# Two layers of four-way attention mixing and a PEER expert feed-forward

A Trainium2 kernel in raw Bass, and a series of changes to it. Each change is traced through the code, then its result is given.

The Sync queue streams weight chunks in pairs into `raw`; ScalarE copies each into `head` as F32R, VectorE subtracts to get `rest`, and the PE multiplies both against activations split the same way into `act_head` and `act_rest`. In the feed-forward VectorE routes 16 units while ScalarE applies Gelu to the first 64 of 128 expert tiles in `acts`, 64 tiles to a half. Gates are built for four tokens at a time, 64 groups to a half, in two slots `b`: VectorE's `make_hot` fills `hot1` and rows 0 and 1 of `hot2`, ScalarE's `hot_second` fills rows 2 and 3, the PE multiplies them into `work[2 + b]`, and `apply_gates` scales the tiles. Each `Count` is a semaphore whose target is `l * per + first + n`. `hot_ready`, `hot_act`, `gate_out` and `gate_used` order one group against the next.

## The inputs

The reference program's inputs, by name, type and shape:

~~~text
x: float32 [1, 256, 1024]
norm_mix: float32 [2, 1024]
w_in: float32 [2, 1024, 2980]
b_forget: float32 [2, 4]
norm_cq: float32 [2, 256]
norm_ckv: float32 [2, 128]
w_uq: float32 [2, 256, 384]
w_ukv: float32 [2, 128, 512]
head_gain: float32 [2, 1024]
w_out: float32 [2, 1024, 1024]
norm_ffn: float32 [2, 1024]
w_query: float32 [2, 1024, 2048]
sub_keys: float32 [2, 8, 2, 128, 128]
expert_u: float32 [2, 16384, 1024]
expert_v: float32 [2, 16384, 1024]
norm_final: float32 [1024]
~~~

## The kernel

This version passes the check below. Parts that the changes do not touch are left out, as marked.

~~~python
from contextlib import ExitStack
import numpy as np
import concourse.bass as bass
from concourse import mybir
F32 = mybir.dt.float32
F32R = mybir.dt.float32r
U32 = mybir.dt.uint32
ACT = mybir.ActivationFunctionType
ALU = mybir.AluOpType
AX_X = mybir.AxisListType.X
P = 128
D_MODEL = 1024
SEQ = 256
DEPTH = 2
HEADS = 4
HEAD_DIM = 64
GROUP_WIDTH = HEADS * HEAD_DIM
MLA_Q_RANK = 256
MLA_KV_RANK = 128
MLA_ROPE = 32
MLA_QK = HEAD_DIM + MLA_ROPE
PEER_HEADS = 8
PEER_KEYS = 128
TOPK = 16
EPS = 1e-6
ROPE_BASE = 10000.0
SCALE = HEAD_DIM ** -0.5
SCALE_MLA = MLA_QK ** -0.5
T = SEQ // P
KT = D_MODEL // P
CHUNK = KT * P
E_TILES = PEER_KEYS
HALF = E_TILES // 2
C_WIDE1, C_TALL, C_WIDE2, C_OUT, C_QUERY, C_U = 0, 8, 16, 24, 32, 48
C_V = C_U + E_TILES
CHUNKS = C_V + E_TILES
PAIRS = CHUNKS // 2
BLK = 3 * P
FV, SV, CQ, CKV, KR, FF = 0, 256, 512, 768, 896, 928
NEG_BIG = -1e30
NEG_OUT = -3.0e38
ACT_STEPS, DVE_STEPS, ROUTE_STEPS = 12, 41, 16
G_MIX, G_HEAD, G_FFN, G_CQ, G_CKV, G_BF, GAINS = 0, 8, 16, 24, 26, 27, 31
W_UQ, W_UKV, W_KEYS, SMALL = 0, 768, 1280, 1280 + 16 * PEER_KEYS
# ... lines 45 to 60 left out
    def rope(dim):
        inv = ROPE_BASE ** (-np.arange(0, dim, 2, dtype=np.float32) / dim)
        ang = (pos[:, None] * inv[None, :]).astype(np.float32)
        cos, sin = np.cos(ang), np.sin(ang)
        table = np.stack([np.concatenate([cos, cos], 1), np.concatenate([-sin, sin], 1)])
        return table.reshape(2, T, P, dim).transpose(2, 0, 1, 3).reshape(P, -1)
# ... lines 67 to 74 left out
MIXER_CONSTS = [("tri_ge", P), ("tri_le", P), ("ones", P), ("decay", HEADS * BLK), ("causal", BLK),
                ("strict", BLK), ("rope64", 2 * T * HEAD_DIM), ("rope32", 2 * T * MLA_ROPE), ("pick", HEADS)]
MIXER_CONST_COLS = sum(n for _, n in MIXER_CONSTS)
def hybrid_ret_fox_sb_mla_peer(nc, x, stream, gains, small, mixer_consts, fixed_consts, gain_final, out):
    with ExitStack() as ctx:
        def sb(name, shape, dt=F32):
            return ctx.enter_context(nc.sbuf_tensor(name, shape, dt))
        class Count:
            def __init__(self, name, per, first=0):
                self.sem, self.per, self.first = ctx.enter_context(nc.semaphore(name)), per, first
            def at(self, l, n):
                return l * self.per + (self.first + n)
        raw = sb("raw", [P, 4, CHUNK])
        head = sb("head", [P, 2, CHUNK], F32R)
        rest = sb("rest", [P, 2, CHUNK], F32R)
        xs = sb("xs", [P, T, D_MODEL])
        arena = sb("arena", [P, E_TILES * SEQ])
        gain = sb("gain", [P, GAINS])
        fixed = sb("fixed", [P, 2 * P])
        ident, iota = fixed[:, 0:P], fixed[:, P:2 * P]
        picked = sb("picked", [P, 3, T, PEER_HEADS * TOPK])
        ss = sb("ss", [P, 2, T])
        css = sb("css", [P, 2, 2, T])
        hss = sb("hss", [P, 2, 32])
        gs = sb("gs", [P, 2, T, PEER_HEADS])
        picked_t = sb("picked_t", [P, 4, SEQ])
        hot_gap = sb("hot_gap", [P, 2, 2, P])
        hot1 = sb("hot1", [P, 2, 4, HALF])
        hot2 = sb("hot2", [P, 2, 4, P])
        top_v = sb("top_v", [P, 2, TOPK])
        top_i = sb("top_i", [P, 2, TOPK], U32)
        top_f = sb("top_f", [P, 2, TOPK])
        left = sb("left", [P, 2, P])
        cand = sb("cand", [P, TOPK * TOPK])
        stage = sb("stage", [P, 2, P])
        best_v = sb("best_v", [P, TOPK])
        best_i = sb("best_i", [P, TOPK], U32)
        rank_i = sb("rank_i", [P, 2, TOPK], U32)
        rank_f = sb("rank_f", [P, 2, TOPK])
        match = sb("match", [P, 2, TOPK * TOPK])
        with nc.sbuf_tensor("act_head", [P, KT, SEQ], F32R) as act_head, \
                nc.sbuf_tensor("act_rest", [P, KT, SEQ], F32R) as act_rest:
            pass
        w_head = sb("w_head", [P, 2, SEQ], F32R)
        w_rest = sb("w_rest", [P, 2, SEQ], F32R)
        used = [0]
        def carve(n):
            used[0] += n
            assert used[0] <= E_TILES * SEQ, used[0]
            return arena[:, used[0] - n:used[0]]
        xn = carve(T * D_MODEL).rearrange("p (t d) -> p t d", t=T)
        wt = [carve(HEADS * BLK).rearrange("p (h n) -> p h n", h=HEADS) for _ in range(4)]
        consts = carve(MIXER_CONST_COLS)
        at, c = 0, {}
        for name, n in MIXER_CONSTS:
            c[name] = consts[:, at:at + n]
# ... lines 131 to 165 left out
        assert 16 * SEQ <= 4 * HEADS * BLK
        acts = arena[:, 0:E_TILES * SEQ].rearrange("p (i s) -> p i s", s=SEQ)
        SCORE_SLOT = E_TILES - T * PEER_HEADS
        def scores(unit):
            return arena[:, bass.ds((unit + SCORE_SLOT) * SEQ, SEQ)]
        acc = [ctx.enter_context(nc.psum_tensor(f"acc{i}", [P, 512], F32)) for i in range(4)]
        work = [ctx.enter_context(nc.psum_tensor(f"work{i}", [P, 512], F32)) for i in range(4)]
# ... lines 173 to 177 left out
        TALLS = 4 + 8 + E_TILES // 2
# ... lines 179 to 229 left out
        hstd_ready = Count("hstd_ready", 1)
        score_out = Count("score_out", 8)
        score_in = Count("score_in", 8)
        UNITS = T * PEER_HEADS
        unit_done = Count("unit_done", UNITS, 1)
        gate_exp = Count("gate_exp", 1)
        gates_done = Count("gates_done", 1)
        picked_turned = Count("picked_turned", 1)
        picked_t_in = Count("picked_t_in", 1)
        staged = Count("staged", UNITS)
        GROUPS = 2 * SEQ // 4
        hot_ready = Count("hot_ready", GROUPS)
        hot_act = Count("hot_act", GROUPS)
        gap_ready = Count("gap_ready", GROUPS)
        gate_out = Count("gate_out", GROUPS)
        gate_used = Count("gate_used", GROUPS, 2)
        w_head_in = Count("w_head_in", E_TILES)
        w_rest_in = Count("w_rest_in", E_TILES, 2)
        out_done = Count("out_done", 0)
        act_step = Count("act_step", ACT_STEPS)
        dve_step = Count("dve_step", DVE_STEPS)
        route_step = Count("route_step", UNITS * ROUTE_STEPS)
        class Steps:
            def __init__(self, eng, count, l):
                self.eng, self.count, self.l, self.n = eng, count, l, 0
            def __call__(self, ins):
                ins.then_inc(self.count.sem, 1)
                self.n += 1
                self.eng.wait_ge(self.count.sem, self.count.at(self.l, self.n))
        passed = ctx.enter_context(nc.semaphore("passed"))
        def after_register_wait(eng):
            eng.sem_inc(passed, 1)
        block = ctx.enter_context(nc.Block())
        @block.sync
        def _(sp):
            def load(pair, slot):
                sp.dma_start(raw[:, 2 * slot:2 * slot + 2, :], stream[pair]).then_inc(raw_in[slot].sem, 16)
            load(0, 0)
            load(1, 1)
            with sp.Fori(1, DEPTH * PAIRS // 2) as k:
                for slot in range(2):
                    sp.wait_ge(rest_in.sem, 4 * k + (2 * slot + rest_in.first - 2))
                    load(2 * k + slot, slot)
            for slot in range(2):
                sp.wait_ge(raw_in[slot].sem, 16 * DEPTH * PAIRS // 2)
        @block.gpsimd
        def _(pool):
            pool.dma_start(fixed[:], fixed_consts).then_inc(fixed_in.sem, 16)
            pool.dma_start(xs[:], x).then_inc(x_in.sem, 16)
            with pool.Fori(0, DEPTH) as l:
                pool.wait_ge(x_ready.sem, x_ready.at(l, 0))
                pool.dma_start(gain[:], gains[l]).then_inc(small_in.sem, 16)
                pool.dma_start(smalls, small[l]).then_inc(small_in.sem, 16)
                pool.dma_start(consts, mixer_consts).then_inc(small_in.sem, 16)
            pool.wait_ge(x_ready.sem, DEPTH + 1)
            pool.dma_start(arena[:, 0:D_MODEL], gain_final.to_broadcast([P, D_MODEL])).then_inc(fixed_in.sem, 16)
        @block.tensor
        def _(pe):
# ... lines 288 to 300 left out
                        mm(o, w, act_head[:, kt, :], start=(kt == 0), stop=False)
                        ins = mm(o, w, act_rest[:, kt, :], start=False, stop=False)
                    ins.then_inc(head_free.sem, 1)
                    if between:
                        between(j)
                    pe.wait_ge(rest_in.sem, rest_in.at(l, c0 + (j + 1)))
                    for kt in range(KT):
                        ins = mm(o, rest[:, s, kt * P:(kt + 1) * P], act_head[:, kt, :],
                                 start=False, stop=(kt == KT - 1))
                    ins.then_inc(chunk_done.sem, 1)
            def gates_of(l, n, b):
                pe.wait_ge(hot_ready.sem, hot_ready.at(l, n + 1))
                pe.wait_ge(hot_act.sem, hot_act.at(l, n + 1))
                pe.wait_ge(gate_used.sem, gate_used.at(l, n - 1))
                for q in range(4):
                    ins = mm(work[2 + b][:, q * HALF:(q + 1) * HALF], hot2[:, b, q, :], hot1[:, b, q, :],
                             start=True, stop=True)
                ins.then_inc(gate_out.sem, 1)
            def wide_chunk(l, cj, s, a_head, a_rest, first, last, between=None):
                pe.wait_ge(head_in.sem, head_in.at(l, cj + 1))
                for t in range(T):
                    for n in range(2):
                        mm(acc[2 * t + n][:], a_head(t), head[:, s, n * 512:(n + 1) * 512], start=first, stop=False)
                for t in range(T):
                    for n in range(2):
# ... lines 326 to 330 left out
                for t in range(T):
                    for n in range(2):
                        ins = mm(acc[2 * t + n][:], a_head(t), rest[:, s, n * 512:(n + 1) * 512], start=False, stop=last)
                ins.then_inc(chunk_done.sem, 1)
            def wide(l, c0):
                for kt in range(KT):
                    wide_chunk(l, c0 + kt, kt % 2, lambda t: act_head[:, kt, t * P:(t + 1) * P],
                               lambda t: act_rest[:, kt, t * P:(t + 1) * P], kt == 0, kt == KT - 1)
            def turn(l, use):
                pe.wait_ge(xn_ready.sem, xn_ready.at(l, use + 1))
                for kt in range(KT):
                    for t in range(T):
                        ins = pe.transpose(work[kt // 2][:, (kt % 2) * SEQ + t * P:(kt % 2) * SEQ + (t + 1) * P],
                                           xn[:, t, kt * P:(kt + 1) * P], ident)
                    if kt % 2:
                        ins.then_inc(turned.sem, 1)
                pe.wait_ge(act_rest_in.sem, act_rest_in.at(l, 4 * use + 4))
            def keys_by_queries(o, k_t, q_t):
                mm(o[:, 0:SEQ], k_t[:, 0:P], q_t, start=True, stop=True)
                return mm(o[:, SEQ:BLK], k_t[:, P:SEQ], q_t[:, P:SEQ], start=True, stop=True)
            def weighted(g, w, v):
                for h in range(HEADS):
                    o = acc[g][:, h * HEAD_DIM:(h + 1) * HEAD_DIM]
                    mm(o, w[:, h, 0:P], v(0, h), start=True, stop=True)
                    o = acc[g][:, GROUP_WIDTH + h * HEAD_DIM:GROUP_WIDTH + (h + 1) * HEAD_DIM]
                    mm(o, w[:, h, P:SEQ], v(0, h), start=True, stop=False)
                    ins = mm(o, w[:, h, SEQ:BLK], v(1, h), start=False, stop=True)
                ins.then_inc(o_out.sem, 1)
            def rows(h):
                return slice((h % 2) * HEAD_DIM, (h % 2 + 1) * HEAD_DIM)
            with pe.Fori(0, DEPTH) as l:
                pe.wait_ge(x_ready.sem, x_ready.at(l, 0))
# ... lines 363 to 432 left out
                def turn_weights(base):
                    for h in range(HEADS):
                        pe.wait_ge(soft_exp.sem, soft_exp.at(l, base + h + 1))
                        for j in range(3):
                            ins = pe.transpose(work[h][:, j * P:(j + 1) * P], soft[:, h, j * P:(j + 1) * P], ident)
                        ins.then_inc(soft_turned.sem, 1)
# ... lines 439 to 476 left out
                ins.then_inc(picked_turned.sem, 1)
                pe.wait_ge(picked_t_in.sem, picked_t_in.at(l, 1))
                after_register_wait(pe)
                with pe.Fori(0, HALF // 4) as u:
                    tall_block(l, C_U + HALF + u * 4, 12 + HALF // 2 + u * 2,
                               lambda j: gates_of(l, 4 * u + j, j % 2))
                def v_block(i0, first, last, with_gates):
                    for j in range(4):
                        pe.wait_ge(w_head_in.sem, w_head_in.at(l, i0 + (j + 1)))
                        pe.wait_ge(w_rest_in.sem, w_rest_in.at(l, i0 + (j + 1)))
                        wide_chunk(l, C_V + i0 + j, j % 2, lambda t: w_head[:, j % 2, t * P:(t + 1) * P],
                                   lambda t: w_rest[:, j % 2, t * P:(t + 1) * P], first and j == 0, last and j == 3,
                                   (lambda: gates_of(l, GROUPS // 2 + i0 + j, j % 2)) if with_gates else None)
# ... lines 490 to 496 left out
        def _(act):
            act.sem_inc(bank_free.sem, 2)
            def split_head(l, cj, slot, raw_slot):
                act.wait_ge(raw_in[raw_slot // 2].sem, raw_in[raw_slot // 2].at(l, 4 * (cj + (4 - raw_slot))))
                act.wait_ge(head_free.sem, head_free.at(l, cj - 1))
                act.wait_ge(rest_in.sem, rest_in.at(l, cj - 1))
                nc.scalar.copy(head[:, slot, :], raw[:, raw_slot, :]).then_inc(head_in.sem, 1)
            def ahead(l, c0, n, j0=0):
                for j in range(j0, j0 + n):
                    split_head(l, c0 + (j + 2), j % 2, (j + 2) % 4)
            def std(l, use, step):
                for t in range(T):
                    step(nc.scalar.activation(scratch, xs[:, t, :], ACT.Square, accum_out=ss[:, 0, t:t + 1]))
                nc.scalar.activation(ss[:, 1, :], ss[:, 0, :], ACT.Sqrt, scale=1.0 / D_MODEL, bias=eps)\
                    .then_inc(std_ready.sem, 1)
            def act_heads(l, use, g0):
                for b in range(4):
                    act.wait_ge(turned.sem, turned.at(l, 4 * use + b + 1))
                    for kt in (2 * b, 2 * b + 1):
                        ins = nc.scalar.activation(act_head[:, kt, :], work[b][:, (kt % 2) * SEQ:(kt % 2 + 1) * SEQ],
                                                   ACT.Copy, scale=gain[:, g0 + kt:g0 + kt + 1])
                    ins.then_inc(act_head_in.sem, 1)
            def weights_exp(l, base, n, scale):
                for h in range(HEADS):
                    act.wait_ge(soft_max.sem, soft_max.at(l, base + h + 1))
                    nc.scalar.activation(soft[:, h, 0:P], soft[:, h, 0:P], ACT.Exp, scale=scale,
                                         bias=mx[:, 2 * n + 1, 0, h:h + 1], accum_out=dn[:, 2 * n, 0, h:h + 1])
                    nc.scalar.activation(soft[:, h, P:BLK], soft[:, h, P:BLK], ACT.Exp, scale=scale,
                                         bias=mx[:, 2 * n + 1, 1, h:h + 1], accum_out=dn[:, 2 * n, 1, h:h + 1])\
                        .then_inc(soft_exp.sem, 1)
            def weights_t(l, base, dst):
                for h in range(HEADS):
                    act.wait_ge(soft_turned.sem, soft_turned.at(l, base + h + 1))
                    nc.scalar.copy(dst[:, h, :], work[h][:, 0:BLK]).then_inc(soft_t_ready.sem, 1)
            eps = EPS
            with act.Fori(0, DEPTH) as l:
# ... lines 533 to 569 left out
                for h in range(HEADS):
                    act.wait_ge(sc_out.sem, sc_out.at(l, h + 1))
                    nc.scalar.activation(zs[:, h, :], work[h][:, 0:BLK], ACT.Copy, scale=SCALE).then_inc(zs_ready.sem, 1)
                act.wait_ge(ff_ready.sem, ff_ready.at(l, 1))
                step(nc.scalar.activation(lf[:, 1, :, :], lf[:, 0, :, :], ACT.Abs))
                step(nc.scalar.activation(lf[:, 1, :, :], lf[:, 1, :, :], ACT.Exp, scale=-1.0))
                nc.scalar.activation(lf[:, 1, :, :], lf[:, 1, :, :], ACT.Ln, bias=1.0).then_inc(ffl_ready.sem, 1)
                act.wait_ge(c_turned.sem, c_turned.at(l, 1))
                for j in range(3):
                    ins = nc.scalar.activation(c_t[:, j, :], acc[2 + j // 2][:, (j % 2) * SEQ:(j % 2 + 1) * SEQ], ACT.Copy,
                                               scale=gain[:, G_CQ + j:G_CQ + j + 1])
                ins.then_inc(c_t_ready.sem, 1)
                act.wait_ge(zs_ready.sem, zs_ready.at(l, HEADS))
                step(nc.scalar.activation(za[:, :, :], zs[:, :, :], ACT.Abs))
                step(nc.scalar.activation(za[:, :, :], za[:, :, :], ACT.Exp, scale=-1.0))
                nc.scalar.activation(za[:, :, :], za[:, :, :], ACT.Ln, bias=1.0).then_inc(lc_ready.sem, 1)
                act.wait_ge(mla_out.sem, mla_out.at(l, 1))
                act.wait_ge(krot_ready.sem, krot_ready.at(l, 1))
# ... lines 588 to 606 left out
                act.wait_ge(hss_ready.sem, hss_ready.at(l, 1))
                nc.scalar.activation(hss[:, 1, :], hss[:, 0, :], ACT.Sqrt, scale=1.0 / HEAD_DIM, bias=eps)\
                    .then_inc(hstd_ready.sem, 1)
                act_heads(l, 1, G_HEAD)
                ahead(l, C_OUT, 8)
                act.wait_ge(x_mid.sem, x_mid.at(l, 1))
                std(l, 1, step)
                act_heads(l, 2, G_FFN)
                with act.Fori(0, 4) as k:
                    for b in range(2):
                        ahead(l, C_QUERY + k * 4, 2, 2 * b)
                        act.wait_ge(chunk_done.sem, chunk_done.at(l, C_QUERY + k * 4 + (2 * b + 2)))
                        nc.scalar.copy(query_t[:, bass.ds(k * 4 + 2 * b, 2), :],
                                       work[b][:].rearrange("p (j s) -> p j s", s=SEQ)).then_inc(bank_free.sem, 1)
                for t in range(T):
                    for m4 in range(4):
                        act.wait_ge(score_out.sem, score_out.at(l, 4 * t + m4 + 1))
                        at = (SCORE_SLOT + t * PEER_HEADS + 2 * m4) * SEQ
                        nc.scalar.copy(arena[:, at:at + 512], work[m4][:]).then_inc(score_in.sem, 1)
                nc.scalar.preload_act_table(ACT.Gelu)
                def hot_second(half, g, b):
                    n = half * (GROUPS // 2) + g
                    act.wait_ge(gate_used.sem, gate_used.at(l, n - 1))
                    tok = [bass.ds(4 * g + q, 1) if not isinstance(g, int) else slice(4 * g + q, 4 * g + q + 1)
                           for q in (2, 3)]
                    for q in range(2):
                        ins = nc.scalar.activation(hot_gap[:, b, q, :], iota, ACT.Square, scale=-1.0,
                                                   bias=picked_t[:, 1, tok[q]])
                    ins.then_inc(gap_ready.sem, 1)
                    act.wait_ge(gap_ready.sem, gap_ready.at(l, n + 1))
                    for q in range(2):
                        ins = nc.scalar.activation(hot2[:, b, 2 + q, :], hot_gap[:, b, q, :], ACT.Relu,
                                                   scale=picked_t[:, 3, tok[q]], bias=picked_t[:, 2, tok[q]])
                    ins.then_inc(hot_act.sem, 1)
                def activations(i0, g0=None):
                    if g0 is not None:
                        hot_second(0, g0, 0)
                    for b in range(2):
                        for j in (2 * b, 2 * b + 1):
                            ahead(l, C_U + i0, 1, j)
                            if g0 is not None and j < 3:
                                hot_second(0, g0 + (j + 1), (j + 1) % 2)
                        act.wait_ge(chunk_done.sem, chunk_done.at(l, C_U + i0 + (2 * b + 2)))
                        nc.scalar.activation(acts[:, bass.ds(i0 + 2 * b, 2), :],
                                             work[b][:].rearrange("p (j s) -> p j s", s=SEQ), ACT.Gelu)\
                            .then_inc(bank_free.sem, 1)
                with act.Fori(0, UNITS) as u:
                    act.wait_ge(unit_done.sem, unit_done.at(l, u))
                    nc.scalar.copy(stage[:, :, :], scores(u).rearrange("p (a n) -> p a n", a=2)).then_inc(staged.sem, 1)
                    activations(u * 4)
                act.wait_ge(unit_done.sem, unit_done.at(l, UNITS))
                nc.scalar.activation(picked[:, 2, :, :], picked[:, 2, :, :], ACT.Exp).then_inc(gate_exp.sem, 1)
                nc.scalar.preload_act_table(ACT.Gelu)
                act.wait_ge(picked_t_in.sem, picked_t_in.at(l, 1))
                with act.Fori(0, HALF // 4) as u:
                    activations(HALF + u * 4, 4 * u)
                def weight_head(i, slot):
                    act.wait_ge(chunk_done.sem, chunk_done.at(l, C_V + i - 1))
                    act.wait_ge(w_rest_in.sem, w_rest_in.at(l, i - 1))
                    nc.scalar.copy(w_head[:, slot, :], acts[:, i, :]).then_inc(w_head_in.sem, 1)
                def v_block(i0, last, with_gates):
                    if with_gates:
                        hot_second(1, i0, 0)
                    for j in range(4):
                        if isinstance(i0, int) and i0 + j + 1 == HALF:
                            act.wait_ge(gate_used.sem, gate_used.at(l, GROUPS))
                        if not (last and j == 3):
                            weight_head(i0 + (j + 1), (j + 1) % 2)
                        if not (last and j >= 2):
                            split_head(l, C_V + i0 + (j + 2), j % 2, (j + 2) % 4)
                        if with_gates and j < 3:
                            hot_second(1, i0 + (j + 1), (j + 1) % 2)
                act.wait_ge(gate_used.sem, gate_used.at(l, GROUPS // 2))
                weight_head(0, 0)
                v_block(0, False, True)
                with act.Fori(1, HALF // 4 - 1) as v:
                    v_block(4 * v, False, True)
                v_block(HALF - 4, False, True)
                with act.Fori(HALF // 4, E_TILES // 4 - 1) as v:
                    v_block(4 * v, False, False)
                v_block(E_TILES - 4, True, False)
                assert step.n == ACT_STEPS, step.n
            act.wait_ge(x_ready.sem, DEPTH + 1)
            for t in range(T):
                nc.scalar.activation(arena[:, (2 + t) * D_MODEL:(3 + t) * D_MODEL], xs[:, t, :], ACT.Square,
                                     accum_out=ss[:, 0, t:t + 1]).then_inc(act_step.sem, 1)
            act.wait_ge(act_step.sem, DEPTH * ACT_STEPS + 2)
            nc.scalar.activation(ss[:, 1, :], ss[:, 0, :], ACT.Sqrt, scale=1.0 / D_MODEL, bias=eps)\
                .then_inc(std_ready.sem, 1)
            act.wait_ge(rot_ready.sem, DEPTH + 1)
            act.dma_start(out, xs[:]).then_inc(out_done.sem, 16)
            act.wait_ge(out_done.sem, 16)
        @block.vector
        def _(dve):
            tt, ts = nc.vector.tensor_tensor, nc.vector.tensor_scalar
            dve.sem_inc(rest_in.sem, 2)
            dve.sem_inc(unit_done.sem, 1)
            dve.sem_inc(gate_used.sem, 2)
            dve.sem_inc(w_rest_in.sem, 2)
            dve.wait_ge(x_in.sem, 16)
            dve.sem_inc(x_ready.sem, 1)
            def split_rest(l, cj, slot, raw_slot):
                dve.wait_ge(head_in.sem, head_in.at(l, cj + 1))
                dve.wait_ge(chunk_done.sem, chunk_done.at(l, cj - 1))
                tt(rest[:, slot, :], raw[:, raw_slot, :], head[:, slot, :].bitcast(F32), ALU.subtract)\
                    .then_inc(rest_in.sem, 1)
            def ahead(l, c0, n, j0=0):
                for j in range(j0, j0 + n):
                    split_rest(l, c0 + (j + 1), (j + 1) % 2, (j + 1) % 4)
            def norm_tokens(l, use, step):
                dve.wait_ge(std_ready.sem, std_ready.at(l, use + 1))
                step(nc.vector.reciprocal(ss[:, 1, :], ss[:, 1, :]))
                for t in range(T):
                    ins = ts(xn[:, t, :], xs[:, t, :], ss[:, 1, t:t + 1], None, ALU.mult)
                ins.then_inc(xn_ready.sem, 1)
            def act_rests(l, use, g0):
                for b in range(4):
                    dve.wait_ge(act_head_in.sem, act_head_in.at(l, 4 * use + b + 1))
                    for kt in (2 * b, 2 * b + 1):
                        ins = nc.vector.scalar_tensor_tensor(
                            out=act_rest[:, kt, :], in0=work[b][:, (kt % 2) * SEQ:(kt % 2 + 1) * SEQ],
                            scalar=gain[:, g0 + kt:g0 + kt + 1], in1=act_head[:, kt, :].bitcast(F32),
                            op0=ALU.mult, op1=ALU.subtract)
                    ins.then_inc(act_rest_in.sem, 1)
            def rope(dst, src, table, heads, half, tmp, step):
                n = 2 * half
                cos, sin = table
                a = tmp[:, 0:heads * n].rearrange("p (h n) -> p h n", h=heads)
                b = tmp[:, 512:512 + heads * n].rearrange("p (h n) -> p h n", h=heads)
                tt(a, src, cos[:, None, :].to_broadcast([P, heads, n]), ALU.mult)
                tt(b[:, :, 0:half], src[:, :, half:n], sin[:, None, 0:half].to_broadcast([P, heads, half]), ALU.mult)
                step(tt(b[:, :, half:n], src[:, :, 0:half], sin[:, None, half:n].to_broadcast([P, heads, half]), ALU.mult))
                ins = tt(dst, a, b, ALU.add)
                return ins
            def table(name, dim, t):
                v = c[name].rearrange("p (a t n) -> p a t n", a=2, t=T)
                return v[:, 0, t, :], v[:, 1, t, :]
            def weights_max(l, base, n, scale, step):
                for h in range(HEADS):
                    dve.wait_ge(soft_out.sem, soft_out.at(l, base + h + 1))
                    if base:
                        dve.wait_ge(soft_turned.sem, soft_turned.at(l, h + 1))
                    step(tt(soft[:, h, :], work[h][:, 0:BLK], c["causal"], ALU.add))
                    nc.vector.reduce_max(mx[:, 2 * n, 0, h:h + 1], soft[:, h, 0:P], AX_X)
                    step(nc.vector.reduce_max(mx[:, 2 * n, 1, h:h + 1], soft[:, h, P:BLK], AX_X))
                    ts(mx[:, 2 * n + 1, :, h], mx[:, 2 * n, :, h], -scale, None, ALU.mult).then_inc(soft_max.sem, 1)
            with dve.Fori(0, DEPTH) as l:
                step = Steps(dve, dve_step, l)
# ... lines 755 to 785 left out
                for h in range(HEADS):
                    dve.wait_ge(sa_out.sem, sa_out.at(l, h + 1))
                    tt(wt[0][:, h, :], work[h][:, 0:BLK], decay[:, h, :], ALU.mult).then_inc(wa_ready.sem, 1)
                dve.wait_ge(cstd_ready.sem, cstd_ready.at(l, 1))
                step(nc.vector.reciprocal(css[:, 1, :, :], css[:, 1, :, :]))
# ... lines 791 to 800 left out
                ts(fc[:, :, 0:HEADS], cum, 1.0 / SCALE, None, ALU.mult)
                ts(fc[:, :, 8 + HEADS:16], cum, -1.0 / SCALE, None, ALU.mult).then_inc(fc_ready.sem, 1)
                dve.wait_ge(fc_turned.sem, fc_turned.at(l, 1))
                step(nc.vector.tensor_copy(fc_t[0:8, :], work[0][0:8, :]))
# ... lines 805 to 810 left out
                strict = c["strict"][:, None, :].to_broadcast([P, HEADS, BLK])
                tt(za[:, :, :], za[:, :, :], strict, ALU.mult).then_inc(sp_ready.sem, 1)
                dve.wait_ge(mla_out.sem, mla_out.at(l, 1))
                for t in range(T):
# ... lines 815 to 825 left out
                dve.wait_ge(ew_ready.sem, ew_ready.at(l, 1))
                tt(wt[2][:, :, :], za[:, :, :], strict, ALU.mult).then_inc(wc_ready.sem, 1)
                weights_max(l, HEADS, 1, SCALE_MLA, step)
                def heads(v):
                    return v.rearrange("p (n d) -> p n d", d=HEAD_DIM)
                def each(v):
                    return v[:, :, None].to_broadcast([P, T * HEADS, HEAD_DIM])
# ... lines 833 to 854 left out
                step(ins)
                tt(xn[:, :, 0:GROUP_WIDTH], xn[:, :, 0:GROUP_WIDTH], rg[:, :, :], ALU.mult).then_inc(xn_ready.sem, 1)
                act_rests(l, 1, G_HEAD)
                ahead(l, C_OUT, 8)
                def add_residual(done):
                    dve.wait_ge(chunk_done.sem, chunk_done.at(l, done))
                    for t in range(T):
                        for n in range(2):
                            x_part = xs[:, t, n * 512:(n + 1) * 512]
                            ins = tt(x_part, x_part, acc[2 * t + n][:], ALU.add)
                    return ins
# ... lines 866 to 873 left out
                with dve.Fori(0, UNITS) as u:
                    marks = [0]
                    def mark(ins):
                        ins.then_inc(route_step.sem, 1)
                        marks[0] += 1
                        return marks[0]
                    def seen(n):
                        dve.wait_ge(route_step.sem, l * route_step.per + u * ROUTE_STEPS + n)
                        after_register_wait(dve)
# ... lines 883 to 898 left out
                    b = mark(vec.max(top_v[:, 1, 8:16], left[:, 1, :]))
                    ahead(l, C_U + u * 4, 1, 1)
                    seen(b)
                    vec.max_index(top_i[:, 0, 8:16], top_v[:, 0, 8:16], left[:, 0, :])
# ... lines 903 to 913 left out
                    a = mark(vec.match_replace(left_c, best_v[:, 0:8], cand[:, :], NEG_OUT))
                    ahead(l, C_U + u * 4, 1, 2)
                    seen(a)
                    seen(mark(vec.max(best_v[:, 8:16], left_c)))
                    seen(mark(vec.max_index(best_i[:, 8:16], best_v[:, 8:16], left_c)))
                    ts(rank_i[:, 0, :], best_i[:, :], 4, None, ALU.logical_shift_right)
                    a = mark(ts(rank_i[:, 1, :], best_i[:, :], 15, None, ALU.bitwise_and))
                    flat = picked[:, :, :, :].rearrange("p a t n -> p a (t n)")[:, :, bass.ds(u * TOPK, TOPK)]
                    ts(flat[:, 2, :], best_v[:, :], best_v[:, 0:1], None, ALU.subtract)
                    seen(a)
                    seen(mark(vec.tensor_copy(rank_f[:, :, :], rank_i[:, :, :])))
                    m = match[:, :, :].rearrange("p a (k r) -> p (a k) r", k=TOPK)
                    seen(mark(tt(m, rank_f[:, :, :].rearrange("p a k -> p (a k)")[:, :, None]
                                 .to_broadcast([P, 2 * TOPK, TOPK]),
                                 iota[:, None, 0:TOPK].to_broadcast([P, 2 * TOPK, TOPK]), ALU.is_equal)))
                    m = match[:, :, :].rearrange("p a (k r) -> p a k r", k=TOPK)
                    a = mark(tt(m, m, top_f[:, :, None, :].to_broadcast([P, 2, TOPK, TOPK]), ALU.mult))
                    ahead(l, C_U + u * 4, 1, 3)
                    seen(a)
                    vec.reduce_sum(flat[:, 0:2, :], m, AX_X).then_inc(unit_done.sem, 1)
                    assert marks[0] == ROUTE_STEPS, marks[0]
                gate = picked[:, 2, :, :].rearrange("p t (h k) -> p (t h) k", k=TOPK)
                gsum = gs[:, :, :, :].rearrange("p a t h -> p a (t h)")
                dve.wait_ge(gate_exp.sem, gate_exp.at(l, 1))
                step(nc.vector.reduce_sum(gsum[:, 0, :], gate, AX_X))
                step(nc.vector.reciprocal(gsum[:, 1, :], gsum[:, 0, :]))
                tt(gate, gate, gsum[:, 1, :, None].to_broadcast([P, UNITS, TOPK]), ALU.mult).then_inc(gates_done.sem, 1)
                dve.wait_ge(picked_turned.sem, picked_turned.at(l, 1))
                nc.vector.tensor_copy(picked_t[:, 0:2, :], work[2][:].rearrange("p (a s) -> p a s", a=2))
                ts(picked_t[:, 3, :], work[3][:, 0:SEQ], -1.0, None, ALU.mult)
                nc.vector.tensor_copy(picked_t[:, 2, :], work[3][:, 0:SEQ]).then_inc(picked_t_in.sem, 1)
                dve.wait_ge(picked_t_in.sem, picked_t_in.at(l, 1))
                after_register_wait(dve)
                def make_hot(half, g, b):
                    now = bass.ds(4 * g, 4) if not isinstance(g, int) else slice(4 * g, 4 * g + 4)
                    tt(hot1[:, b, :, :], iota[:, None, half * HALF:(half + 1) * HALF].to_broadcast([P, 4, HALF]),
                       picked_t[:, 0, now, None].to_broadcast([P, 4, HALF]), ALU.is_equal)
                    for q in range(2):
                        tok = bass.ds(4 * g + q, 1) if not isinstance(g, int) else slice(4 * g + q, 4 * g + q + 1)
                        ins = ts(hot2[:, b, q, :], iota, picked_t[:, 1, tok], picked_t[:, 2, tok],
                                 ALU.is_equal, ALU.mult)
                    ins.then_inc(hot_ready.sem, 1)
                def apply_gates(half, g, b):
                    dve.wait_ge(gate_out.sem, gate_out.at(l, half * (GROUPS // 2) + g + 1))
                    now = bass.ds(4 * g, 4) if not isinstance(g, int) else slice(4 * g, 4 * g + 4)
                    a = acts[:, half * HALF:(half + 1) * HALF, now]
                    tt(a, a, work[2 + b][:, 0:4 * HALF].rearrange("p (q i) -> p i q", q=4), ALU.mult)\
                        .then_inc(gate_used.sem, 1)
                with dve.Fori(0, HALF // 4) as u:
                    for j in range(4):
                        make_hot(0, 4 * u + j, j % 2)
                        ahead(l, C_U + HALF + u * 4, 1, j)
                        apply_gates(0, 4 * u + j, j % 2)
                def weight_rest(i, slot):
                    dve.wait_ge(w_head_in.sem, w_head_in.at(l, i + 1))
                    dve.wait_ge(chunk_done.sem, chunk_done.at(l, C_V + i - 1))
                    tt(w_rest[:, slot, :], acts[:, i, :], w_head[:, slot, :].bitcast(F32), ALU.subtract)\
                        .then_inc(w_rest_in.sem, 1)
                def v_block(i0, last, with_gates):
                    for j in range(4):
                        if with_gates:
                            make_hot(1, i0 + j, j % 2)
                        if not (last and j == 3):
                            ahead(l, C_V + i0, 1, j)
                            if not (with_gates and j == 3):
                                weight_rest(i0 + (j + 1), (j + 1) % 2)
                        if with_gates:
                            apply_gates(1, i0 + j, j % 2)
                            if j == 3:
                                weight_rest(i0 + (j + 1), (j + 1) % 2)
                weight_rest(0, 0)
                v_block(0, False, True)
                with dve.Fori(1, HALF // 4) as v:
                    v_block(4 * v, False, True)
                with dve.Fori(HALF // 4, E_TILES // 4 - 1) as v:
                    v_block(4 * v, False, False)
                v_block(E_TILES - 4, True, False)
                add_residual(CHUNKS).then_inc(x_ready.sem, 1)
                assert step.n == DVE_STEPS, step.n
            dve.wait_ge(std_ready.sem, DEPTH * 2 + 1)
            nc.vector.reciprocal(ss[:, 1, :], ss[:, 1, :]).then_inc(dve_step.sem, 1)
            dve.wait_ge(dve_step.sem, DEPTH * DVE_STEPS + 1)
            dve.wait_ge(fixed_in.sem, 32)
            for t in range(T):
                ins = nc.vector.scalar_tensor_tensor(out=xs[:, t, :], in0=xs[:, t, :], scalar=ss[:, 1, t:t + 1],
                                                     in1=arena[:, 0:D_MODEL], op0=ALU.mult, op1=ALU.mult)
            ins.then_inc(rot_ready.sem, 1)
def stream_layout(w_in, w_out, w_query, expert_u, expert_v):
# ... lines 1002 to 1005 left out
    def wide(m):
        return m.reshape(-1, P, CHUNK)
    def tall(m):
        return m.reshape(KT, P, -1, P).transpose(2, 1, 0, 3).reshape(-1, P, CHUNK)
# ... lines 1010 to 1016 left out
def kernel(x, norm_mix, w_in, b_forget, norm_cq, norm_ckv, w_uq, w_ukv, head_gain, w_out,
# ... lines 1018 to 1020 left out
    def a(v):
        return np.asarray(v)
    def per_partition(v):
        return a(v).reshape(DEPTH, -1, P).transpose(0, 2, 1)
# ... lines 1025 to 1033 left out
    arrays = {
# ... lines 1035 to 1039 left out
        "fixed_consts": np.concatenate([np.eye(P), np.tile(np.arange(P), (P, 1))], 1),
# ... lines 1041 to 1044 left out
    args = {n: nc.dram_tensor(n, v.shape, F32, kind="ExternalInput").ap() for n, v in arrays.items()}
    out = nc.dram_tensor("out", (P, T, D_MODEL), F32, kind="ExternalOutput").ap()
# ... lines 1047 to 1050 left out
~~~

## The check

Each version is built for the chip and then run in the instruction-level simulator with its race detector on. The run must end, and the outputs must be finite and agree with the reference within bounds. A version can fail by a data race (a PSUM bank conflict among them), a semaphore race, a deadlock, NaN or inf, wrong values, a read of memory that it has not written, or a refusal by the build. The simulator fills memory that was never written with NaN and refuses most reads of bytes that still belong to an earlier tile.

## Change 1, to the kernel above

~~~diff
--- before.py
+++ after.py
@@ -657,9 +657,8 @@
                 act.wait_ge(unit_done.sem, unit_done.at(l, UNITS))
                 nc.scalar.activation(picked[:, 2, :, :], picked[:, 2, :, :], ACT.Exp).then_inc(gate_exp.sem, 1)
                 nc.scalar.preload_act_table(ACT.Gelu)
-                act.wait_ge(picked_t_in.sem, picked_t_in.at(l, 1))
                 with act.Fori(0, HALF // 4) as u:
-                    activations(HALF + u * 4, 4 * u)
+                    activations(HALF + u * 4)
                 def weight_head(i, slot):
                     act.wait_ge(chunk_done.sem, chunk_done.at(l, C_V + i - 1))
                     act.wait_ge(w_rest_in.sem, w_rest_in.at(l, i - 1))
~~~

The change stops ScalarE from calling hot_second during the second-half activations loop, by dropping the g0 argument, and removes its wait on picked_t_in before that loop. Two things are to be checked: whether hot_act.sem still reaches each value that gates_of waits for, and whether hot2[:, b, 2:4, :] is written for every first-half group before gates_of multiplies by it.

`hot_act` starts at 0, and its only increment stands at the end of `hot_second`. The calls left are `hot_second(1, ...)` in ScalarE's `v_block`, which follow the whole loop of `activations(HALF + u * 4)` and the wait for `gate_used.at(l, GROUPS // 2)`, 2 + 64 = 66. The PE calls `gates_of(l, 4 * u + j, j % 2)` from the first chunk of the second half, `C_U + HALF` = 112, and there awaits `hot_act.at(0, 1)` = 1. It stops in `between(j)`, after chunk 112's head products.

ScalarE's first pass splits chunk 114, because chunk 112 has given `head_free`. At j = 1 `split_head` for chunk 115 is to rewrite `head[:, 1, :]`, which holds chunk 113, and awaits `head_free` from that chunk's products. The PE issues those only after the `gates_of` where it stands. VectorE stops too, in `apply_gates`, on `gate_out` of group 0.

For the second place, no instruction writes `hot2[:, b, 2:4, :]` for first-half groups. The matmuls that would read those rows stand behind the same `hot_act` wait, so the circle closes first.

Verdict: it deadlocks.

Result: the version deadlocked.

~~~text
DeadlockException: Deadlock detected!
simulate(): machine quiescent with 5 timeline(s) still parked — deadlock:
  Core 0: ACT waits for PE, PE waits for ACT.
  The program has branches, so an instruction said to be still to come may never run.
  Core 0: ACT is stuck at I-2761 (EventSemaphore, just before kernel.py:503): head_free (Sem104) is 115 and must be >= 116. PE I-161 (Matmult, kernel.py:326) adds 1 on each pass of its loop, and PE is stuck in that loop at I-1445; 59 more instructions would add to it.
  Core 0: PE is stuck at I-1445 (EventSemaphore, just before kernel.py:316): hot_act (Sem167) is 0 and must be >= 1. ACT I-2826 (Activation, kernel.py:638) would add 1, but comes 23 instructions after I-2761, where ACT is stuck; 11 more instructions would add to it.
[cut]
~~~

## Change 2, to the kernel above

~~~diff
--- before.py
+++ after.py
@@ -310,7 +310,6 @@
                     ins.then_inc(chunk_done.sem, 1)
             def gates_of(l, n, b):
                 pe.wait_ge(hot_ready.sem, hot_ready.at(l, n + 1))
-                pe.wait_ge(hot_act.sem, hot_act.at(l, n + 1))
                 pe.wait_ge(gate_used.sem, gate_used.at(l, n - 1))
                 for q in range(4):
                     ins = mm(work[2 + b][:, q * HALF:(q + 1) * HALF], hot2[:, b, q, :], hot1[:, b, q, :],
@@ -940,7 +939,6 @@
                 tt(gate, gate, gsum[:, 1, :, None].to_broadcast([P, UNITS, TOPK]), ALU.mult).then_inc(gates_done.sem, 1)
                 dve.wait_ge(picked_turned.sem, picked_turned.at(l, 1))
                 nc.vector.tensor_copy(picked_t[:, 0:2, :], work[2][:].rearrange("p (a s) -> p a s", a=2))
-                ts(picked_t[:, 3, :], work[3][:, 0:SEQ], -1.0, None, ALU.mult)
                 nc.vector.tensor_copy(picked_t[:, 2, :], work[3][:, 0:SEQ]).then_inc(picked_t_in.sem, 1)
                 dve.wait_ge(picked_t_in.sem, picked_t_in.at(l, 1))
                 after_register_wait(dve)
~~~

The change removes the wait on hot_act in gates_of and the VectorE instruction that writes picked_t[:, 3, :] from work[3]. Two things are to be checked: whether picked_t[:, 3, :] holds the negated gates when hot_second takes its scale from it, and whether some remaining wait orders ScalarE's writes of hot2[:, b, 2:4, :] before the matmuls of gates_of.

The two `tensor_copy` calls left on VectorE write `picked_t[:, 0:2, :]` and `picked_t[:, 2, :]`; no printed line writes plane 3 any more. ScalarE waits for `picked_t_in.at(l, 1)`, which covers planes 0 to 2, and enters `hot_second(0, g0, 0)` with g0 = 0. Its `gate_used` target is 2 - 1 = 1, already met by the initial 2. Two Square activations read plane 1, `gap_ready` reaches 1, and the first Relu takes `scale=picked_t[:, 3, tok[q]]` at column 2. Those bytes were never written, and no order of the engines can supply them.

For the second place, `gates_of` keeps `hot_ready`, which VectorE raises after rows 0 and 1, and `gate_used.at(l, n - 1)`, which counts groups up to n - 2. Neither follows ScalarE's Relu of group n, so the matmuls with q = 2 and 3 are unordered against it: a second fault. Plane 3 is met first. The Relu is ScalarE's third activation after `picked_t_in`, while the PE needs three VectorE instructions of `make_hot` and then the products of rows 0 and 1.

Verdict: it reads memory that it has not written, or goes out of bounds.

Result: the version read memory that it had not written, or went out of bounds.

~~~text
RuntimeError: Attempt to read data for sbuf tensor picked_t (id: 18) accessed memory that's uninitialized
~~~

## Change 3, to the kernel above

~~~diff
--- before.py
+++ after.py
@@ -97,7 +97,7 @@
         css = sb("css", [P, 2, 2, T])
         hss = sb("hss", [P, 2, 32])
         gs = sb("gs", [P, 2, T, PEER_HEADS])
-        picked_t = sb("picked_t", [P, 4, SEQ])
+        picked_t = sb("picked_t", [P, 4, SEQ + 4])
         hot_gap = sb("hot_gap", [P, 2, 2, P])
         hot1 = sb("hot1", [P, 2, 4, HALF])
         hot2 = sb("hot2", [P, 2, 4, P])
@@ -639,12 +639,10 @@
                                                    scale=picked_t[:, 3, tok[q]], bias=picked_t[:, 2, tok[q]])
                     ins.then_inc(hot_act.sem, 1)
                 def activations(i0, g0=None):
-                    if g0 is not None:
-                        hot_second(0, g0, 0)
                     for b in range(2):
                         for j in (2 * b, 2 * b + 1):
                             ahead(l, C_U + i0, 1, j)
-                            if g0 is not None and j < 3:
+                            if g0 is not None:
                                 hot_second(0, g0 + (j + 1), (j + 1) % 2)
                         act.wait_ge(chunk_done.sem, chunk_done.at(l, C_U + i0 + (2 * b + 2)))
                         nc.scalar.activation(acts[:, bass.ds(i0 + 2 * b, 2), :],
@@ -658,6 +656,7 @@
                 nc.scalar.activation(picked[:, 2, :, :], picked[:, 2, :, :], ACT.Exp).then_inc(gate_exp.sem, 1)
                 nc.scalar.preload_act_table(ACT.Gelu)
                 act.wait_ge(picked_t_in.sem, picked_t_in.at(l, 1))
+                hot_second(0, 0, 0)
                 with act.Fori(0, HALF // 4) as u:
                     activations(HALF + u * 4, 4 * u)
                 def weight_head(i, slot):
@@ -665,8 +664,6 @@
                     act.wait_ge(w_rest_in.sem, w_rest_in.at(l, i - 1))
                     nc.scalar.copy(w_head[:, slot, :], acts[:, i, :]).then_inc(w_head_in.sem, 1)
                 def v_block(i0, last, with_gates):
-                    if with_gates:
-                        hot_second(1, i0, 0)
                     for j in range(4):
                         if isinstance(i0, int) and i0 + j + 1 == HALF:
                             act.wait_ge(gate_used.sem, gate_used.at(l, GROUPS))
@@ -674,7 +671,7 @@
                             weight_head(i0 + (j + 1), (j + 1) % 2)
                         if not (last and j >= 2):
                             split_head(l, C_V + i0 + (j + 2), j % 2, (j + 2) % 4)
-                        if with_gates and j < 3:
+                        if with_gates and not (isinstance(i0, int) and i0 + j + 1 == HALF):
                             hot_second(1, i0 + (j + 1), (j + 1) % 2)
                 act.wait_ge(gate_used.sem, gate_used.at(l, GROUPS // 2))
                 weight_head(0, 0)
@@ -939,9 +936,12 @@
                 step(nc.vector.reciprocal(gsum[:, 1, :], gsum[:, 0, :]))
                 tt(gate, gate, gsum[:, 1, :, None].to_broadcast([P, UNITS, TOPK]), ALU.mult).then_inc(gates_done.sem, 1)
                 dve.wait_ge(picked_turned.sem, picked_turned.at(l, 1))
-                nc.vector.tensor_copy(picked_t[:, 0:2, :], work[2][:].rearrange("p (a s) -> p a s", a=2))
-                ts(picked_t[:, 3, :], work[3][:, 0:SEQ], -1.0, None, ALU.mult)
-                nc.vector.tensor_copy(picked_t[:, 2, :], work[3][:, 0:SEQ]).then_inc(picked_t_in.sem, 1)
+                for to, n in ((0, SEQ), (SEQ, 4)):
+                    nc.vector.tensor_copy(picked_t[:, 0:2, to:to + n],
+                                          work[2][:].rearrange("p (a s) -> p a s", a=2)[:, :, 0:n])
+                    ts(picked_t[:, 3, to:to + n], work[3][:, 0:n], -1.0, None, ALU.mult)
+                    ins = nc.vector.tensor_copy(picked_t[:, 2, to:to + n], work[3][:, 0:n])
+                ins.then_inc(picked_t_in.sem, 1)
                 dve.wait_ge(picked_t_in.sem, picked_t_in.at(l, 1))
                 after_register_wait(dve)
                 def make_hot(half, g, b):
~~~

The change issues each block's first hot_second at the end of the block before, and widens picked_t by four columns that repeat its first four. Two things are to be checked: whether the gate_used value that hot_second awaits at j == 3 in activations can arrive before the Gelu that follows, and whether hot_second(0, HALF, 0) reads the picked_t columns that group GROUPS // 2 needs.

At j == 3 the call is `hot_second(0, g0 + 4, 0)`, so n = g0 + 4 and the target `gate_used.at(l, n - 1)` counts groups up to g0 + 2. That group needs `gates_of` in the block's chunk 2, with that chunk's head, split by ScalarE at j = 0, and `hot_act` for g0 + 2, given at j = 1. VectorE's `ahead` before that `apply_gates` needs the head of chunk 3, split at j = 1. The Gelu with b = 0 is also already issued. Nothing in the chain uses the Gelu that follows. In `v_block` the same call awaits group i0 + 2 of the second half, whose head, weight and `hot_second` were issued by j = 2.

With g0 = 60 the last pass calls `hot_second(0, 64, 0)`: n = 64 is `GROUPS // 2`, b = 0, and `tok` is columns 258 and 259. The added loop fills columns 256 to 259 from columns 0 to 3 before `picked_t_in`, so these are tokens 2 and 3. The calls number 1 + 64 + 63 = 128, matching `GROUPS` for the next layer's targets.

Verdict: it passes the check.

Result: the version passed the check.

## Change 4, to the kernel above

This one passes the check and is taken as given; a later change starts from it.

~~~diff
--- before.py
+++ after.py
@@ -239,8 +239,6 @@
         staged = Count("staged", UNITS)
         GROUPS = 2 * SEQ // 4
         hot_ready = Count("hot_ready", GROUPS)
-        hot_act = Count("hot_act", GROUPS)
-        gap_ready = Count("gap_ready", GROUPS)
         gate_out = Count("gate_out", GROUPS)
         gate_used = Count("gate_used", GROUPS, 2)
         w_head_in = Count("w_head_in", E_TILES)
@@ -310,7 +308,6 @@
                     ins.then_inc(chunk_done.sem, 1)
             def gates_of(l, n, b):
                 pe.wait_ge(hot_ready.sem, hot_ready.at(l, n + 1))
-                pe.wait_ge(hot_act.sem, hot_act.at(l, n + 1))
                 pe.wait_ge(gate_used.sem, gate_used.at(l, n - 1))
                 for q in range(4):
                     ins = mm(work[2 + b][:, q * HALF:(q + 1) * HALF], hot2[:, b, q, :], hot1[:, b, q, :],
@@ -624,28 +621,9 @@
                         at = (SCORE_SLOT + t * PEER_HEADS + 2 * m4) * SEQ
                         nc.scalar.copy(arena[:, at:at + 512], work[m4][:]).then_inc(score_in.sem, 1)
                 nc.scalar.preload_act_table(ACT.Gelu)
-                def hot_second(half, g, b):
-                    n = half * (GROUPS // 2) + g
-                    act.wait_ge(gate_used.sem, gate_used.at(l, n - 1))
-                    tok = [bass.ds(4 * g + q, 1) if not isinstance(g, int) else slice(4 * g + q, 4 * g + q + 1)
-                           for q in (2, 3)]
-                    for q in range(2):
-                        ins = nc.scalar.activation(hot_gap[:, b, q, :], iota, ACT.Square, scale=-1.0,
-                                                   bias=picked_t[:, 1, tok[q]])
-                    ins.then_inc(gap_ready.sem, 1)
-                    act.wait_ge(gap_ready.sem, gap_ready.at(l, n + 1))
-                    for q in range(2):
-                        ins = nc.scalar.activation(hot2[:, b, 2 + q, :], hot_gap[:, b, q, :], ACT.Relu,
-                                                   scale=picked_t[:, 3, tok[q]], bias=picked_t[:, 2, tok[q]])
-                    ins.then_inc(hot_act.sem, 1)
-                def activations(i0, g0=None):
-                    if g0 is not None:
-                        hot_second(0, g0, 0)
+                def activations(i0):
                     for b in range(2):
-                        for j in (2 * b, 2 * b + 1):
-                            ahead(l, C_U + i0, 1, j)
-                            if g0 is not None and j < 3:
-                                hot_second(0, g0 + (j + 1), (j + 1) % 2)
+                        ahead(l, C_U + i0, 2, 2 * b)
                         act.wait_ge(chunk_done.sem, chunk_done.at(l, C_U + i0 + (2 * b + 2)))
                         nc.scalar.activation(acts[:, bass.ds(i0 + 2 * b, 2), :],
                                              work[b][:].rearrange("p (j s) -> p j s", s=SEQ), ACT.Gelu)\
@@ -657,16 +635,13 @@
                 act.wait_ge(unit_done.sem, unit_done.at(l, UNITS))
                 nc.scalar.activation(picked[:, 2, :, :], picked[:, 2, :, :], ACT.Exp).then_inc(gate_exp.sem, 1)
                 nc.scalar.preload_act_table(ACT.Gelu)
-                act.wait_ge(picked_t_in.sem, picked_t_in.at(l, 1))
                 with act.Fori(0, HALF // 4) as u:
-                    activations(HALF + u * 4, 4 * u)
+                    activations(HALF + u * 4)
                 def weight_head(i, slot):
                     act.wait_ge(chunk_done.sem, chunk_done.at(l, C_V + i - 1))
                     act.wait_ge(w_rest_in.sem, w_rest_in.at(l, i - 1))
                     nc.scalar.copy(w_head[:, slot, :], acts[:, i, :]).then_inc(w_head_in.sem, 1)
-                def v_block(i0, last, with_gates):
-                    if with_gates:
-                        hot_second(1, i0, 0)
+                def v_block(i0, last):
                     for j in range(4):
                         if isinstance(i0, int) and i0 + j + 1 == HALF:
                             act.wait_ge(gate_used.sem, gate_used.at(l, GROUPS))
@@ -674,17 +649,15 @@
                             weight_head(i0 + (j + 1), (j + 1) % 2)
                         if not (last and j >= 2):
                             split_head(l, C_V + i0 + (j + 2), j % 2, (j + 2) % 4)
-                        if with_gates and j < 3:
-                            hot_second(1, i0 + (j + 1), (j + 1) % 2)
                 act.wait_ge(gate_used.sem, gate_used.at(l, GROUPS // 2))
                 weight_head(0, 0)
-                v_block(0, False, True)
+                v_block(0, False)
                 with act.Fori(1, HALF // 4 - 1) as v:
-                    v_block(4 * v, False, True)
-                v_block(HALF - 4, False, True)
+                    v_block(4 * v, False)
+                v_block(HALF - 4, False)
                 with act.Fori(HALF // 4, E_TILES // 4 - 1) as v:
-                    v_block(4 * v, False, False)
-                v_block(E_TILES - 4, True, False)
+                    v_block(4 * v, False)
+                v_block(E_TILES - 4, True)
                 assert step.n == ACT_STEPS, step.n
             act.wait_ge(x_ready.sem, DEPTH + 1)
             for t in range(T):
@@ -940,7 +913,6 @@
                 tt(gate, gate, gsum[:, 1, :, None].to_broadcast([P, UNITS, TOPK]), ALU.mult).then_inc(gates_done.sem, 1)
                 dve.wait_ge(picked_turned.sem, picked_turned.at(l, 1))
                 nc.vector.tensor_copy(picked_t[:, 0:2, :], work[2][:].rearrange("p (a s) -> p a s", a=2))
-                ts(picked_t[:, 3, :], work[3][:, 0:SEQ], -1.0, None, ALU.mult)
                 nc.vector.tensor_copy(picked_t[:, 2, :], work[3][:, 0:SEQ]).then_inc(picked_t_in.sem, 1)
                 dve.wait_ge(picked_t_in.sem, picked_t_in.at(l, 1))
                 after_register_wait(dve)
@@ -948,7 +920,7 @@
                     now = bass.ds(4 * g, 4) if not isinstance(g, int) else slice(4 * g, 4 * g + 4)
                     tt(hot1[:, b, :, :], iota[:, None, half * HALF:(half + 1) * HALF].to_broadcast([P, 4, HALF]),
                        picked_t[:, 0, now, None].to_broadcast([P, 4, HALF]), ALU.is_equal)
-                    for q in range(2):
+                    for q in range(4):
                         tok = bass.ds(4 * g + q, 1) if not isinstance(g, int) else slice(4 * g + q, 4 * g + q + 1)
                         ins = ts(hot2[:, b, q, :], iota, picked_t[:, 1, tok], picked_t[:, 2, tok],
                                  ALU.is_equal, ALU.mult)
~~~

## Change 5, on top of change 4

This one passes the check and is taken as given; later changes start from it.

~~~diff
--- before.py
+++ after.py
@@ -97,8 +97,7 @@
         css = sb("css", [P, 2, 2, T])
         hss = sb("hss", [P, 2, 32])
         gs = sb("gs", [P, 2, T, PEER_HEADS])
-        picked_t = sb("picked_t", [P, 4, SEQ])
-        hot_gap = sb("hot_gap", [P, 2, 2, P])
+        picked_t = sb("picked_t", [P, 3, SEQ])
         hot1 = sb("hot1", [P, 2, 4, HALF])
         hot2 = sb("hot2", [P, 2, 4, P])
         top_v = sb("top_v", [P, 2, TOPK])
@@ -239,6 +238,8 @@
         staged = Count("staged", UNITS)
         GROUPS = 2 * SEQ // 4
         hot_ready = Count("hot_ready", GROUPS)
+        hot_act = Count("hot_act", GROUPS)
+        gap_ready = Count("gap_ready", GROUPS)
         gate_out = Count("gate_out", GROUPS)
         gate_used = Count("gate_used", GROUPS, 2)
         w_head_in = Count("w_head_in", E_TILES)
~~~

## Change 6, on top of change 5

~~~diff
--- before.py
+++ after.py
@@ -97,9 +97,6 @@
         css = sb("css", [P, 2, 2, T])
         hss = sb("hss", [P, 2, 32])
         gs = sb("gs", [P, 2, T, PEER_HEADS])
-        picked_t = sb("picked_t", [P, 3, SEQ])
-        hot1 = sb("hot1", [P, 2, 4, HALF])
-        hot2 = sb("hot2", [P, 2, 4, P])
         top_v = sb("top_v", [P, 2, TOPK])
         top_i = sb("top_i", [P, 2, TOPK], U32)
         top_f = sb("top_f", [P, 2, TOPK])
@@ -114,6 +111,9 @@
         with nc.sbuf_tensor("act_head", [P, KT, SEQ], F32R) as act_head, \
                 nc.sbuf_tensor("act_rest", [P, KT, SEQ], F32R) as act_rest:
             pass
+        picked_t = sb("picked_t", [P, 3, SEQ])
+        hot1 = sb("hot1", [P, 2, 4, HALF])
+        hot2 = sb("hot2", [P, 2, 4, P])
         w_head = sb("w_head", [P, 2, SEQ], F32R)
         w_rest = sb("w_rest", [P, 2, SEQ], F32R)
         used = [0]
@@ -238,8 +238,6 @@
         staged = Count("staged", UNITS)
         GROUPS = 2 * SEQ // 4
         hot_ready = Count("hot_ready", GROUPS)
-        hot_act = Count("hot_act", GROUPS)
-        gap_ready = Count("gap_ready", GROUPS)
         gate_out = Count("gate_out", GROUPS)
         gate_used = Count("gate_used", GROUPS, 2)
         w_head_in = Count("w_head_in", E_TILES)
~~~

The change allocates picked_t, hot1 and hot2 after the closed act_head and act_rest scope, ahead of w_head and w_rest, and deletes the counters hot_act and gap_ready. Two things are to be checked: whether tall_block's last reads of act_head and act_rest precede VectorE's first writes of picked_t, hot1 and hot2, and whether w_head and w_rest at their new addresses are written only after those reads.

`act_head` and `act_rest` take 8 KiB a partition each, and their scope closes at `pass`, so what is allocated next lies on their bytes. `picked_t` takes 3 * 256 * 4 bytes, 3 KiB, the size of planes kt = 0 to 2 of `act_head`. VectorE writes it before raising `picked_t_in`. The PE waits for `picked_t_in.at(l, 1)` and only then runs `tall_block` for the 64 chunks of the second half, whose matmuls read `act_head[:, kt, :]` from kt = 0. The last reads therefore follow the write, and the first of them finds the keys in `picked_t` where the activations stood. A chip would multiply by those values as well.

`hot1` and `hot2`, 2 and 4 KiB, fall on the remaining planes of `act_head` and the start of `act_rest`, a second fault. It is met later, because `make_hot` runs only after `picked_t_in`, when plane 0 is already lost. `w_head` and `w_rest` do hold: `weight_head(0, 0)` follows the last Gelu, which waited for `chunk_done.at(l, C_V)`, and `weight_rest` follows `w_head_in`.

Verdict: it reads memory that it has not written, or goes out of bounds.

Result: the version read memory that it had not written, or went out of bounds.

~~~text
RuntimeError: Attempt to read data for sbuf tensor act_head (id: 29) accessed memory that's potentially conflicting with
  - picked_t (line 81, 
~~~
